# A change to a kernel

A Trainium2 kernel in raw Bass. Each change is traced through the code before it is run; then its result is given, and at the end why.

## The inputs

From the reference program:

~~~python
D_MODEL = 1024
BATCH = 1
SEQ = 2048
DEPTH = 1
DEC_BATCH = 8
DEC_SEQ = 1
PAST_LEN = 2048
PAGE_SIZE = 128
HEAD_DIM = 64
N_HEADS = 8
D_ATT = N_HEADS * HEAD_DIM
D_CONV = D_MODEL - D_ATT
D_MIX = D_ATT + D_CONV
DILATED_CFGS = ((128, 1), (512, 4), (2048, 16))
WIN_MAX = max(w for w, _ in DILATED_CFGS)
ATT_BLK = 128
CONV_W = 31
NUM_BUCKETS = 32
MAX_DISTANCE = WIN_MAX
N_GROUPS = 4
EXPERTS_PER_GROUP = 8
N_EXPERTS = N_GROUPS * EXPERTS_PER_GROUP
TOP_K = 2
D_EXPERT = 512
EXPERT_BLK = 128
EPS = 1e-6
NEG_INF = -1e30
D_IN = 3 * D_ATT + 2 * D_CONV
kernel_name = 'hybrid_dilated_attn_conformer_conv_hmoe_step'
_drawn_inputs = setup_inputs
def setup_inputs(seed: int = 0) -> dict:
    key = jax.random.key(seed)
    ks = jax.random.split(key, 26)
    nrm = lambda k, s, sc: jax.random.normal(k, s, jnp.float32) * sc
    D = D_MODEL
    return {
        'x_prompt': nrm(ks[0], (BATCH, SEQ, D), 1.0),
        'x_sample': nrm(ks[1], (DEC_BATCH, DEC_SEQ, D), 1.0),
        'cache_k': nrm(ks[2], (DEPTH, DEC_BATCH, WIN_MAX, N_HEADS, HEAD_DIM), 1.0),
        'cache_v': nrm(ks[3], (DEPTH, DEC_BATCH, WIN_MAX, N_HEADS, HEAD_DIM), 1.0),
        'state_conv': nrm(ks[4], (DEPTH, DEC_BATCH, CONV_W - 1, D_CONV), 0.5),
        'c_prompt': nrm(ks[5], (BATCH, D), 1.0),
        'c_sample': nrm(ks[6], (DEC_BATCH, D), 1.0),
        'rel_bias': nrm(ks[7], (NUM_BUCKETS, N_HEADS), 0.1),
        'w_ada': nrm(ks[8], (DEPTH, D, 6 * D), 0.5 * D ** -0.5),
        'b_ada': nrm(ks[9], (DEPTH, 6 * D), 0.01),
        'g_norm1': 1.0 + nrm(ks[10], (DEPTH, D), 0.01),
        'w_in': nrm(ks[11], (DEPTH, D, D_IN), D ** -0.5),
        'conv_w': nrm(ks[12], (DEPTH, CONV_W, D_CONV), CONV_W ** -0.5),
        'conv_b': nrm(ks[13], (DEPTH, D_CONV), 0.01),
        'ln_g': 1.0 + nrm(ks[14], (DEPTH, D_CONV), 0.01),
        'ln_b': nrm(ks[15], (DEPTH, D_CONV), 0.01),
        'w_out': nrm(ks[16], (DEPTH, D_MIX, D), D_MIX ** -0.5),
        'g_norm2': 1.0 + nrm(ks[17], (DEPTH, D), 0.01),
        'w_router_group': nrm(ks[18], (DEPTH, D, N_GROUPS), D ** -0.5),
        'b_router_group': nrm(ks[19], (DEPTH, N_GROUPS), 0.01),
        'w_router_expert': nrm(ks[20], (DEPTH, D, N_EXPERTS), D ** -0.5),
        'b_router_expert': nrm(ks[21], (DEPTH, N_EXPERTS), 0.01),
        'w_expert_gate': nrm(ks[22], (DEPTH, N_EXPERTS, D, D_EXPERT), D ** -0.5),
        'w_expert_up': nrm(ks[23], (DEPTH, N_EXPERTS, D, D_EXPERT), D ** -0.5),
        'w_expert_down': nrm(ks[24], (DEPTH, N_EXPERTS, D_EXPERT, D), D_EXPERT ** -0.5),
        'g_final': 1.0 + nrm(ks[25], (D,), 0.01),
    }
def setup_inputs(seed=0):
    import zlib
    import numpy as np
    out = dict(_drawn_inputs(seed))
    spreads = {}
    factors = {'rel_bias': 8.0,
     'b_ada': 3.798,
     'g_norm1': 5.799,
     'conv_b': 8.0,
     'ln_g': 8.0,
     'ln_b': 8.0,
     'g_norm2': 7.69,
     'b_router_group': 8.0,
     'b_router_expert': 15.304,
     'g_final': 32.063}
    for name, (base, spread) in spreads.items():
        noise = np.random.default_rng([zlib.crc32(name.encode()), seed]).standard_normal(out[name].shape)
        drawn = base * np.exp(spread * noise) if base else spread * noise
        out[name] = jnp.asarray(drawn.astype(out[name].dtype))
    for name, factor in factors.items():
        out[name] = (out[name] * factor).astype(out[name].dtype)
    return out
~~~

## The kernel

This version passes the check below. Parts that the changes do not touch are left out, as marked.

~~~python
from contextlib import ExitStack
import math
import numpy as np
import concourse.bass as bass
import concourse.mybir as mybir
from concourse.alu_op_type import AluOpType as ALU
F32 = mybir.dt.float32
F32R = mybir.dt.float32r
I32 = mybir.dt.int32
U32 = mybir.dt.uint32
ACT = mybir.ActivationFunctionType
AX = mybir.AxisListType
ds = bass.ds
P = 128
SEQ = 2048
DEC = 8
D = 1024
KD = D // P
HEADS = 8
DH = 64
DATT = HEADS * DH
DCONV = D - DATT
KC = DCONV // P
# ... lines 24 to 29 left out
GROUPS = 4
PER = 8
NEXP = GROUPS * PER
# ... lines 33 to 36 left out
TILES = SEQ // P
# ... lines 38 to 46 left out
MOD_FIRST = 2 * D // 512
def t5_bucket(dist):
    n = np.maximum(np.asarray(dist), 0)
    half = BUCKETS // 2
# ... lines 51 to 106 left out
def decoder_step(nc, t, const_at, stop_after=99):
    with ExitStack() as whole:
# ... lines 109 to 111 left out
        def const(name, rows=P):
            n, w = const_at[name]
            return K[0:rows, n:n + w]
# ... lines 115 to 137 left out
        with ExitStack() as both:
# ... lines 139 to 156 left out
            state["rows"] = [both.enter_context(nc.sbuf_tensor(f"O{n}", [P, DATT], F32)) for n in range(2)]
# ... lines 158 to 187 left out
    def sem(name):
        mine.append(nc.alloc_semaphore(name))
        return mine[-1]
# ... lines 191 to 202 left out
def setup_and_projection(nc, t, dr, const, K, const_at, state):
# ... lines 204 to 209 left out
    with ExitStack() as ctx:
        def sb(name, shape, dt=F32):
            return ctx.enter_context(nc.sbuf_tensor(name, shape, dt))
        def ps(name, shape):
            return ctx.enter_context(nc.psum_tensor(name, shape, F32))
        sem = stage_semaphores(nc, ctx)
# ... lines 216 to 220 left out
        SSQ, MS, RSTD, SSQD, MSD, RSTDD = (STATS[:, n:n + 1] for n in range(6))
# ... lines 222 to 243 left out
        ident_in, c_in, rb_in, band_in, b_in, g_in, taps_in = (sem(f"{x}_in") for x in ("ident", "c", "rb", "band", "ada_b", "g1", "taps"))
# ... lines 245 to 277 left out
        with nc.Block() as block:
            @block.sync
            def _(sp):
# ... lines 281 to 285 left out
                for s in range(ADA + 4 * CHUNKS):
# ... lines 287 to 293 left out
                    else:
                        n, ks = quarter(s)
# ... lines 296 to 391 left out
            def _(act):
# ... lines 393 to 398 left out
                nc.scalar.copy(CT[:], TP[:, :, 0:32]).then_inc(ct_ready, 1)
# ... lines 400 to 410 left out
                for b in range(3):
                    nc.scalar.copy(VE[b], PJ[0:HEADS, b, 0:VEC]).then_inc(vec_ready, 1)
                nc.scalar.copy(state["decbias"][:], PJ[0:DEC * HEADS, 3, 0:3 * P + 3]).then_inc(bias_taken, 1)
                def upper(s):
                    n, ks = quarter(s)
                    act.wait_ge(ring_in[s % 4], s // 4 * 16 + 16)
                    nc.scalar.copy(WH[:, n, ks], RING[:, s % 4]).then_inc(hi_ready, 1)
# ... lines 418 to 428 left out
                def take_turned(tile):
# ... lines 430 to 432 left out
                    for half in range(2):
                        ks = slice(half * KD // 2, (half + 1) * KD // 2)
                        nc.scalar.copy(HTH[:, ks], TP[:, ks]).then_inc(hth_ready, 1)
                def take_glu(tile):
# ... lines 437 to 441 left out
                    for c in range(KC):
                        nc.scalar.copy(GEXT[:, c, slot_of(tile, c)], GT[:, c]).then_inc(ext_ready, 1)
# ... lines 444 to 464 left out
                nc.scalar.copy(HT, TP[:, 0:2]).then_inc(ht_ready, 1)
                squares(0, P)
                act.wait_ge(taps_psum, 1)
                nc.scalar.copy(taps, GT[:, :, 0:TAPS + 1]).then_inc(taps_ready, 1)
                act.wait_ge(gain_ready, 1)
                nc.scalar.copy(SHIFT.rearrange("p (n q c) -> p n q c", n=2, q=4), picked_rows(0)).then_inc(shift_ready, 1)
# ... lines 471 to 492 left out
            def _(dve):
# ... lines 494 to 519 left out
                def lower_chunk(n, parts=range(4)):
                    for k in parts:
                        s = ADA + 4 * n + k
                        dve.wait_ge(hi_ready, s - ADA + 1)
                        ks = quarter(s)[1]
                        nc.vector.tensor_tensor(WL[:, n, ks], RING[:, s % 4], WH[:, n, ks], ALU.subtract).then_inc(lo_ready, 1)
# ... lines 526 to 532 left out
                def rest_of_turned(tile):
                    for half in range(2):
                        ks = slice(half * KD // 2, (half + 1) * KD // 2)
                        dve.wait_ge(hth_ready, 2 * tile + half + 1)
                        nc.vector.tensor_tensor(HTL[:, ks], TP[:, ks], HTH[:, ks], ALU.subtract).then_inc(htl_ready, 1)
# ... lines 538 to 541 left out
                def convolved(tile):
                    dve.wait_ge(ext_ready, KC * (tile + 1))
# ... lines 544 to 588 left out
            def _(pe):
# ... lines 590 to 592 left out
                    mm = nc.tensor.transpose(TP[:, k, 0:32], CN[:, k * P:(k + 1) * P], const("ident", 32)[:, 0:32])
# ... lines 594 to 615 left out
                    mm = nc.tensor.transpose(GT[:, c, 0:TAPS + 1], CW[:, c * P:(c + 1) * P], const("ident")[0:TAPS + 1, 0:TAPS + 1])
# ... lines 617 to 625 left out
                    mm = nc.tensor.transpose(TP[:, n], XQ[:, n], const("ident"))
# ... lines 627 to 649 left out
                        mm = nc.tensor.transpose(TP[:, k], H[:, k * P:(k + 1) * P], const("ident"))
                    mm.then_inc(h_turned, 1)
                def turn_glu(tile):
                    pe.wait_ge(glu_ready, tile + 1)
                    if tile:
                        pe.wait_ge(ext_ready, KC * tile)
# ... lines 656 to 659 left out
                        mm = nc.tensor.transpose(GT[:, c], SIG[:, c * P:(c + 1) * P], const("ident"))
# ... lines 661 to 707 left out
def prompt_attention(nc, t, dr, const, state):
# ... lines 709 to 737 left out
    def rounds(engine, body, spans=((0, 0), (1, 2), (3, 3), (4, 7), (8, 8), (9, 10), (11, 11))):
# ... lines 739 to 747 left out
    def wait(engine, signal, value):
        if not (isinstance(value, int) and value <= 0):
            engine.wait_ge(signal, value)
    with ExitStack() as ctx:
        def sb(name, shape, dt=F32):
            return ctx.enter_context(nc.sbuf_tensor(name, shape, dt))
        def ps(name, shape):
            return ctx.enter_context(nc.psum_tensor(name, shape, F32))
        sem = stage_semaphores(nc, ctx)
# ... lines 757 to 807 left out
        with nc.Block() as block:
            @block.sync
            def _(sp):
# ... lines 811 to 821 left out
                def free(g, signal, value):
                    wait(sp, signal, value)
# ... lines 824 to 867 left out
            def _(pool):
# ... lines 869 to 884 left out
                for at in range(BLOCKS - 4):
                    r, n1 = place(at)
                    store(Round(at // 4, at % 4, at // 4), branch(at), r, n1 * P)
                    if at == 30:
                        pool.wait_ge(conv_step, KC * CONV)
# ... lines 890 to 897 left out
                pool.wait_ge(conv_out, 16 * KC)
# ... lines 899 to 901 left out
            def _(dve):
                def convolve(first, last):
                    for x in range(first, min(last, KC * CONV)):
# ... lines 905 to 910 left out
                        elif j == 1:
                            wait(dve, conv_step, 2 * CONV * n)
# ... lines 913 to 926 left out
                def maxima(g):
                    b, wide = branch(g.at), keys(g.at) * P
                    ml = ML[g.q]
                    wait(dve, ml_out[g.q], 16 * g.first if g.fixed else g.step * 16)
                    for hh in range(2):
                        dve.wait_ge(s_done, g.count(0, 2, hh + 1))
                        wait(dve, exp_done, g.count(1, 2, hh + 1))
# ... lines 934 to 974 left out
            def _(act):
                def take_qk(g, back):
                    act.wait_ge(q_turned, g.count(back, 1, 1))
                    nc.scalar.copy(QT[(g.q - back) % 2][:], XP[:]).then_inc(qt_ready, 1)
                    act.wait_ge(k_turned, g.count(back, 1, 1))
                    nc.scalar.copy(KT[:, :, (g.q - back) % 4], TB[0][:]).then_inc(kt_ready, 1)
                def take_rows(g, back):
# ... lines 982 to 985 left out
                    elif g.fixed:
                        wait(act, o_out[n], 16 * ((g.at - back) // 2))
                    else:
                        act.wait_ge(o_out[n], g.step * 32 + 16 * ((g.q - back) // 2))
                    nc.scalar.copy(O[n][:], XP[:].rearrange("p a b -> p (a b)")).then_inc(o_taken, 1)
                def take_probs(g, back):
                    if keys(g.at - back) == 2:
                        for u in range(2):
                            act.wait_ge(wide_turned, g.among(True, back, 4, u + 1))
                            nc.scalar.copy(PTS[:, u], TB[u][:]).then_inc(wide_first, 1)
# ... lines 996 to 1009 left out
                def ahead(g):
# ... lines 1011 to 1013 left out
                    for n, at in enumerate((14, 34)):
                        if g == at:
                            if n:
                                act.wait_ge(conv_out, 16 * KC)
                            act.dma_start(QB[n], dr["dec"][0:1, 4 * n:4 * n + 4].to_broadcast([P, 4, DATT])).then_inc(dq_in[n], 16)
                    for x, at, products in ((0, 33, 0), (1, 35, 0), (2, 36, 0), (3, 40, 8), (4, 41, 8), (5, 42, 8), (6, 43, 8),
                                            (7, 47, 16), (8, 47, 16)):
                        if g == at:
                            if x < 2:
                                act.wait_ge(mx_done, 8 * (x + 1) * 4 * SEGMENT)
                            elif x == 2:
                                act.wait_ge(conv_out, 16 * KC)
                            else:
                                act.wait_ge(dec_products, products)
                            col, ks = (MOD_FIRST + x // 2) * 512, slice(x % 2 * KD // 2, (x % 2 + 1) * KD // 2)
                            act.dma_start(state["ada"][x], t["w_ada"][0].rearrange("(k p) n -> p k n", p=P)[:, ks, col:col + 512]).then_inc(state["ada_in"][x], 16)
# ... lines 1030 to 1054 left out
            def _(pe):
# ... lines 1056 to 1062 left out
                        mm = nc.tensor.transpose(XP[:, h], QN[q % 2][:, h * P:(h + 1) * P], const("ident"))
# ... lines 1064 to 1071 left out
                        mm = nc.tensor.transpose(TB[0][:, h], KN[q % 2][:, h * P:(h + 1) * P], const("ident"))
                    mm.then_inc(k_turned, 1)
                def scores(g):
# ... lines 1075 to 1077 left out
                    for hh in range(2):
                        wait(pe, nm_ready, g.count(1, 2, hh + 1))
# ... lines 1080 to 1094 left out
                        mm = nc.tensor.transpose(XP[:, h], OTS[:, h], const("ident"))
# ... lines 1096 to 1101 left out
                        mm = nc.tensor.transpose(TB[u % 2][:, n], PR[head // HH][:, head % HH, k * P:(k + 1) * P], const("ident"))
                    mm.then_inc(wide_turned if nk == 2 else narrow_turned, 1)
                def probs_taken(g, back, u):
                    if keys(g.at - back) == 1:
                        pe.wait_ge(narrow_taken, g.among(False, back, 2, u + 1))
                    elif u < 2:
# ... lines 1108 to 1110 left out
                def values(g, back, u):
                    nk, q = keys(g.at - back), (g.q - back) % 4
                    if u == 0:
                        step = (g.at - back) // 4 if g.fixed else None
                        pe.wait_ge(v_in[q], 16 * step + 16 if g.fixed else g.step * 16 + 16 * ((g.q - back) // 4 + 1))
                        wait(pe, ot_taken, g.count(back))
# ... lines 1117 to 1180 left out
def decode_mixers(nc, t, dr, const, const_at, state):
    TS = TAPS - 1
    KEYS = 3 * P
    BH = DEC * HEADS
    CV, SC, dv_in = state["dec_v"], state["dec_sums"], state["dec_in"][2]
    with ExitStack() as ctx:
        def sb(name, shape, dt=F32):
            return ctx.enter_context(nc.sbuf_tensor(name, shape, dt))
        def ps(name, shape):
            return ctx.enter_context(nc.psum_tensor(name, shape, F32))
        sem = stage_semaphores(nc, ctx)
# ... lines 1192 to 1210 left out
        STP, PTP, CP = ps("STP", [BH, 3, P]), ps("PTP", [P, 3, BH]), ps("CP", [DEC, DCONV])
        OD = [ps(f"OD{g}", [P, DATT]) for g in range(2)]
        SMALL = ps("SMALLD", [BH, HEADS])
        N0P, P8P, AT = SMALL[:, 0:1], SMALL[0:DEC], CP
        MP = [ps(f"MPD{p}", [P, P]) for p in range(2)]
# ... lines 1216 to 1222 left out
        with nc.Block() as block:
# ... lines 1224 to 1254 left out
            def _(act):
                def take_modulation(chunks):
                    for n in chunks:
                        act.wait_ge(mod_in_psum, n + 1)
                        nc.scalar.copy(MO[:, n], MP[n % 2][:]).then_inc(mod_ready, 1)
# ... lines 1260 to 1266 left out
                nc.scalar.copy(N0[:], N0P).then_inc(new_there, 1)
# ... lines 1268 to 1271 left out
                nc.scalar.copy(P8[:], P8P).then_inc(p8_ready, 1)
# ... lines 1273 to 1280 left out
            def _(dve):
# ... lines 1282 to 1313 left out
                nc.vector.tensor_tensor(CVN[:], CP[:], CVN[:], ALU.add).then_inc(cstep, 1)
# ... lines 1315 to 1337 left out
            def _(pe):
# ... lines 1339 to 1354 left out
                for n in range(3):
                    mm = nc.tensor.transpose(STP[:, n], SC[:, n], const("ident"))
# ... lines 1357 to 1362 left out
                for n in range(3):
                    mm = nc.tensor.transpose(PTP[:, n], SS[:, n * P:(n + 1) * P], const("ident")[0:BH, 0:BH])
# ... lines 1365 to 1368 left out
                for n in range(2):
                    mm = nc.tensor.matmul(CP[:], const("tapsum", 4 * TS)[:, n * DEC:(n + 1) * DEC], ST[:, n], start=n == 0, stop=n == 1)
# ... lines 1371 to 1384 left out
def output_projection_and_routing(nc, t, dr, const, const_at, state):
# ... lines 1386 to 1392 left out
    def there(tile, last=TILES):
        return not isinstance(tile, int) or 0 <= tile <= last
    def wait(engine, signal, value):
        if not (isinstance(value, int) and value <= 0):
            engine.wait_ge(signal, value)
    def rows_of(tile):
        return DEC if isinstance(tile, int) and tile == TILES else P
    def which_of(tile):
        return 1 if isinstance(tile, int) and tile == TILES else 0
    with ExitStack() as ctx:
        def sb(name, shape, dt=F32):
            return ctx.enter_context(nc.sbuf_tensor(name, shape, dt))
        def ps(name, shape):
            return ctx.enter_context(nc.psum_tensor(name, shape, F32))
        sem = stage_semaphores(nc, ctx)
        NR = GROUPS + NEXP
# ... lines 1409 to 1415 stand in the diff
        MIX = sb("MIX", [P, D])
        sb("MIX_PAD", [P, P // 4])
        MTH, MTL = sb("MT_H", [P, KD, P], F32R), sb("MT_L", [P, KD, P], F32R)
        HA = KD // 2
# ... lines 1420 to 1422 left out
        X2, SQ, SSQ, MS, RSTD, H2, H2T = sb("X2", [P, D]), sb("SQ3", [P, D]), sb("SSQ3", [P, 1]), sb("MS3", [P, 1]), sb("RSTD3", [P, 1]), sb("H2", [P, D]), sb("H2T", [P, KD, P])
        LOG, G8, GM, GI, GF, NG = sb("LOG", [P, NR]), sb("G8", [P, 8]), sb("GM", [P, 8]), sb("GI", [P, 8], U32), sb("GF", [P, 1]), sb("NG", [P, 1])
        GE, ZG, OG, LS, L8, V8, I8, I2 = (sb("GE", [P, GROUPS]), sb("ZG", [P, 1]), sb("OG", [P, GROUPS]), sb("LS", [P, GROUPS, PER]), sb("L8", [P, PER]),
# ... lines 1426 to 1432 left out
        BR = sb("BR", [P, NR])
        FULL, SMALL1, INDEX = (sb(x, [P, NEXP]) for x in ("FULLS", "SMALL1", "RUNINDEX"))
        SUMS = [sb(f"SUMS{n}", [P, 2, 2 * NEXP]) for n in range(2)]
        HEADS_ = sb("RUNHEADS", [P, NEXP + 1])
# ... lines 1437 to 1444 stand in the diff
        astep, exp_b, att_ready, conv_turned, bn_done, ln_rs, y_norm, th_ready = (
            sem("astep"), sem("exp_b"), sem("att_ready"), sem("conv_turned"), sem("bn_done"), sem("ln_rs"), sem("y_norm"), sem("th3_ready"))
        mix_turned, proj_done, x2_half, x2_ready, ssq_ready, rstd_half, rstd_ready, h2_half, h2_ready = (
            sem("mix_turned"), sem("proj_done"), sem("x2_half"), sem("x2_ready"), sem("ssq3_ready"), sem("rstd3_half"), sem("rstd3_ready"), sem("h2_half"), sem("h2_ready"))
        h2_turned, h2t_ready, logits_done, rstep, gmax_ready, group_exp, gap_ready, gap_exp, picked, rank_done, counted, slot_ready = (
            sem("h2_turned"), sem("h2t_ready"), sem("logits_done"), sem("rstep"), sem("gmax_ready"), sem("group_exp"), sem("gap_ready"), sem("gap_exp"), sem("picked"),
            sem("rank_done"), sem("counted"), sem("slot_ready"))
        att_half, cstep, w_done, kstep = sem("att_half"), sem("choose_step"), sem("w_done"), sem("rank_step")
# ... lines 1453 to 1455 left out
        with nc.Block() as block:
            @block.sync
            def _(sp):
# ... lines 1459 to 1467 left out
                def first_expert(name, n):
# ... lines 1469 to 1471 left out
                    for half in range(2):
                        ks = slice(half * KD // 2, half * KD // 2 + KD // 2)
                        sp.dma_start(dst[:, ks], w[:, ks]).then_inc(state["first_in"][n][half], 16)
                def round_(i):
# ... lines 1476 to 1480 left out
                    if there(i - 1):
                        sp.wait_ge(x2_ready, i * 16)
                        n = rows_of(i - 1)
                        sp.dma_start(dr["x2"][ds(behind, n)], X2[0:n]).then_inc(x2_out, 16)
                    if there(i + 2, TILES - 1):
                        wait(sp, conv_turned, taken)
# ... lines 1487 to 1493 left out
                    if there(i - 1):
                        sp.wait_ge(h2_ready, i)
                        n = rows_of(i - 1)
                        sp.dma_start(dr["h2"][ds(behind, n)], H2[0:n]).then_inc(h2_out, 16)
                    if there(i + 2, TILES - 1):
                        wait(sp, att_ready, taken)
# ... lines 1500 to 1506 stand in the diff
                        first_expert("w_expert_gate", 0)
                    if isinstance(i, int) and i == TILES - 1:
                        first_expert("w_expert_up", 1)
                load(0, 0)
# ... lines 1511 to 1516 left out
            def _(pool):
                pool.iota(state["token"][:], [[P, ALLT]], base=0, channel_multiplier=1).then_inc(preset, 1)
                pool.memset(CNT[:], 0.0).then_inc(preset, 1)
                pool.memset(G8[:], -3e38).then_inc(preset, 1)
# ... lines 1521 to 1526 stand in the diff
                    pool.wait_ge(ln_rs, i * 4 + 1)
                    wait(pool, y_norm, i)
                    pool.tensor_tensor(RS[:], VE[:], const("neghalf"), ALU.pow).then_inc(ln_rs, 1)
                    pool.wait_ge(ln_rs, i * 4 + 2)
# ... lines 1531 to 1548 left out
                def place(i, rows):
                    wait(pool, slot_out, i * 32)
# ... lines 1551 to 1555 left out
                    pool.tensor_copy(column("rank", i), R2[:, None, :]).then_inc(rank_kept, 1)
# ... lines 1557 to 1567 left out
                def round_(i):
                    if there(i - 1):
                        add_rows(i - 1, rows_of(i - 1))
                    if there(i - 3):
                        keep_weight(i - 3)
                    if there(i - 1):
                        scale(i - 1)
                    if there(i + 1, TILES - 1):
                        normalise(i + 1)
                    if there(i - 3):
                        place(i - 3, rows_of(i - 3))
                    if there(i - 2):
# ... lines 1580 to 1590 left out
            def _(act):
# ... lines 1592 to 1594 left out
                def take_att(i):
# ... lines 1596 to 1598 left out
                    nc.scalar.copy(MTH[:, 0:HA], TPS[:, 0:HA]).then_inc(att_hi, 1)
                def take_conv(i):
                    if isinstance(i, int) and i == DECT:
                        nc.scalar.copy(MTH[:, HA:], TPS[:, HA:]).then_inc(conv_hi, 1)
# ... lines 1603 to 1606 left out
                    for c in range(KC):
                        nc.scalar.activation(TH[:, c], TPS[:, HA + c], ACT.Tanh, scale=LNH[:, 0, c:c + 1], bias=LNH[:, 1, c:c + 1])
                        ins = nc.scalar.activation(YT[:, c], TPS[:, HA + c], ACT.Identity, scale=LN[:, 0, c:c + 1], bias=LN[:, 1, c:c + 1])
                    ins.then_inc(th_ready, 1)
                def take_swish(i):
                    act.wait_ge(swished, i + 1)
                    nc.scalar.copy(MTH[:, HA:], YT[:]).then_inc(conv_hi, 1)
                def upper(k):
                    act.wait_ge(wo_in[k // 2], 16)
                    nc.scalar.activation(WOH[:, k], WO[:, k], ACT.Copy, scale=1.0 if k < HA else 0.5).then_inc(w_hi_ready, 1)
                def squares(i, rows):
                    act.wait_ge(x2_ready, i * 16 + 16)
                    nc.scalar.activation(SQ[0:rows], X2[0:rows], ACT.Square, scale=D ** -0.5, accum_out=SSQ[0:rows]).then_inc(ssq_ready, 1)
# ... lines 1620 to 1625 stand in the diff
                    act.wait_ge(gap_ready, i + 1)
                    nc.scalar.activation(EV[:], DV[:], ACT.Exp).then_inc(gap_exp, 1)
                act.dma_start(CC[:], dr["conv"].rearrange("(c p) s -> p c s", p=P)[:, :, 0:P]).then_inc(cc_in, 16)
                with nc.allow_non_contiguous_dma(reason="a channel of the norm's gain and bias to each partition"):
                    act.dma_start(LN[:, 0], t["ln_g"].rearrange("o (c p) -> p (o c)", p=P)).then_inc(ln_in, 16)
                    act.dma_start(LN[:, 1], t["ln_b"].rearrange("o (c p) -> p (o c)", p=P)).then_inc(ln_in, 16)
                act.sem_inc(x2_out, 16)
                act.sem_inc(h2_out, 16)
                def conv_norm(i):
                    act.wait_ge(ln_rs, i * 4 + 4)
                    wait(act, mix_turned, i)
                    nc.scalar.activation(MIX[:, DATT:], CP[:].rearrange("p c t -> p (c t)"), ACT.Identity, scale=RS[:], bias=NMR[:]).then_inc(y_norm, 1)
                def round_(i):
                    if there(i - 1):
                        take_h2(i - 1)
                    if isinstance(i, int) and i == -1:
                        for k in range(HA):
# ... lines 1643 to 1648 stand in the diff
                            upper(k)
                    if there(i):
                        squares(i, rows_of(i))
                    if there(i + 1, TILES - 1):
                        take_swish(i + 1)
                    if there(i - 1):
                        route_exps(i - 1)
                    if there(i + 2, TILES - 1):
# ... lines 1657 to 1662 left out
            def _(dve):
# ... lines 1664 to 1687 left out
                def moments(i):
                    dve.wait_ge(conv_turned, i + 1)
                    nc.vector.bn_stats(BS[:], CP[:].rearrange("p c t -> p (c t)")).then_inc(bn_done, 1)
                    dve.wait_ge(bn_done, i * 2 + 1)
                    nc.vector.memset(PAUSE[:], 0.0)
                    nc.vector.bn_aggr(MV[:], BS[:]).then_inc(bn_done, 1)
                def att_rest(i):
                    dve.wait_ge(att_hi, i + 1)
                    nc.vector.tensor_tensor(MTL[:, 0:HA], TPS[:, 0:HA], MTH[:, 0:HA], ALU.subtract).then_inc(att_lo, 1)
                def swish(i):
                    if isinstance(i, int) and i == DECT:
                        return
                    dve.wait_ge(th_ready, i + 1)
                    stt(YT[:], TH[:], 1.0, YT[:], ALU.add, ALU.mult).then_inc(swished, 1)
                def conv_rest(i):
                    src = TPS[:, HA:] if isinstance(i, int) and i == DECT else YT[:]
# ... lines 1704 to 1708 left out
                def gated(i, rows, which):
                    dve.wait_ge(proj_done, i + 1)
                    dve.wait_ge(x2_out, i * 16 + 16)
                    wait(dve, h2_half, i)
                    nc.vector.tensor_tensor(X2[0:rows], OP[0:rows], GATE[0:rows, which], ALU.mult).then_inc(x2_half, 1)
# ... lines 1714 to 1716 left out
                def norm(i, rows, which):
                    dve.wait_ge(rstd_ready, i + 1)
                    dve.wait_ge(h2_out, i * 16 + 16)
                    wait(dve, h2_turned, i)
                    stt(H2[0:rows], X2[0:rows], RSTD[0:rows], GAIN[0:rows, which], ALU.mult, ALU.mult).then_inc(h2_half, 1)
                def take_logits(i):
                    dve.wait_ge(logits_done, i + 1)
                    wait(dve, rank_done, i)
                    if isinstance(i, int) and i == 0:
                        dve.wait_ge(bias_in, 32)
                    nc.vector.tensor_tensor(LOG[:], LP[:], BR[:], ALU.add).then_inc(logits_taken, 1)
                RST = 9
                def route(i):
# ... lines 1730 to 1735 left out
                    step(nc.vector.tensor_copy(G8[:, 0:GROUPS], LOG[:, 0:GROUPS]))
# ... lines 1737 to 1741 left out
                    step(nc.vector.tensor_scalar(OG[:], const("iota")[:, 0:GROUPS], GF[:], None, ALU.is_equal))
                    step(nc.vector.tensor_tensor(LS[:], LOG[:, GROUPS:].rearrange("p (g e) -> p g e", e=PER), OG[:, :, None].to_broadcast([P, GROUPS, PER]), ALU.mult))
# ... lines 1744 to 1749 left out
                def choose(i):
                    nc.vector.tensor_copy(I2[:], I8[:, 0:2]).then_inc(cstep, 1)
                    dve.wait_ge(cstep, i * 5 + 1)
                    wait(dve, expert_kept, i)
                    stt(EID[:], GF[:].to_broadcast([P, 2]), float(PER), I2[:], ALU.mult, ALU.add).then_inc(cstep, 1)
                    dve.wait_ge(cstep, i * 5 + 2)
                    nc.vector.tensor_tensor(OH[:], const("iota")[:, None, :].to_broadcast([P, 2, NEXP]), EID[:, :, None].to_broadcast([P, 2, NEXP]), ALU.is_equal).then_inc(cstep, 1)
                    dve.wait_ge(cstep, i * 5 + 3)
                    nc.vector.tensor_tensor(A[:], OH[:, 0], OH[:, 1], ALU.add).then_inc(picked, 1)
                def weigh(i):
                    dve.wait_ge(gap_exp, i + 1)
                    wait(dve, weight_kept, i)
# ... lines 1762 to 1766 left out
                def rank(i, rows):
                    dve.wait_ge(rank_done, i + 1)
                    nc.vector.tensor_tensor(CNT[0:rows], CNT[0:rows], A[0:rows], ALU.add).then_inc(counted, 1)
                    nc.vector.tensor_tensor(RSEL[:], OH[:], RP[:, None, :].to_broadcast([P, 2, NEXP]), ALU.mult).then_inc(kstep, 1)
                    dve.wait_ge(kstep, i * 2 + 1)
                    wait(dve, rank_kept, i)
                    nc.vector.tensor_reduce(R2[:], RSEL[:], AX.X, ALU.add).then_inc(kstep, 1)
                    dve.wait_ge(kstep, i * 2 + 2)
                    wait(dve, slot_copied, i)
                    stt(SLOT[:], EID[:], float(CAP), R2[:], ALU.mult, ALU.add).then_inc(slot_ready, 1)
                    dve.wait_ge(counted, i + 1)
# ... lines 1778 to 1810 left out
                    dve.wait_ge(table_ready, 1)
                def round_(i):
                    if there(i - 1):
                        gated(i - 1, rows_of(i - 1), which_of(i - 1))
                    if there(i - 3):
# ... lines 1816 to 1842 stand in the diff
                    if there(i + 1, TILES - 1):
                        branches(i + 1)
                    if there(i - 1):
                        shifted(i - 1, rows_of(i - 1), which_of(i - 1))
                    if there(i + 1, TILES - 1):
                        branch_shares(i + 1)
                        wait(dve, mix_turned, i + 1)
                        attended(i + 1)
                    if isinstance(i, int) and i == -1:
                        dve.wait_ge(ln_in, 32)
                        nc.vector.tensor_scalar(LNH[:], LN[:], 0.5, None, ALU.mult).then_inc(lnh_ready, 1)
# ... lines 1854 to 1857 left out
                nc.vector.tensor_copy(state["count"][:], NP_[:]).then_inc(count_ready, 1)
# ... lines 1859 to 1862 left out
            def _(pe):
                def turn_conv(i):
# ... lines 1865 to 1867 left out
                    for c in range(KC):
                        mm = nc.tensor.transpose(CP[:, c], CC[:, c], const("ident"))
                    mm.then_inc(conv_turned, 1)
                def turn_mix(i, dec=False):
# ... lines 1872 to 1882 left out
                    for k in range(KD):
                        mm = nc.tensor.transpose(TPS[:, k], MIX[:, k * P:(k + 1) * P], const("ident"))
                    mm.then_inc(mix_turned, 1)
                def project(i):
# ... lines 1887 to 1889 left out
                    def products(x, w, ks, start=False, stop=False):
                        for n in range(D // 512):
                            for k in ks:
                                mm = nc.tensor.matmul(OP[:, n * 512:(n + 1) * 512], x[:, k], w[:, k, n * 512:(n + 1) * 512],
                                                      start=start and k == ks[0], stop=stop and k == ks[-1])
                        return mm
                    for ks, hi, lo in ((range(HA), att_hi, att_lo), (range(HA, KD), conv_hi, conv_lo)):
                        pe.wait_ge(hi, i + 1)
# ... lines 1898 to 1903 stand in the diff
                            pe.wait_ge(w_lo_ready, ks[-1] + 1)
                        mm = products(MTH, WOL, ks, stop=ks[0] == HA)
# ... lines 1906 to 1911 stand in the diff
                def logits(i):
# ... lines 1913 to 1923 stand in the diff
                        pe.wait_ge(counted, i)
                        pe.wait_ge(kstep, i * 2)
                    nc.tensor.matmul(RP[:], const("before", rows), A[0:rows], start=True, stop=False)
                    nc.tensor.matmul(RP[:], const("ones"), CNT[:], start=False, stop=True).then_inc(rank_done, 1)
# ... lines 1928 to 1933 stand in the diff
                        ranks(i - 2, rows_of(i - 2))
                    if isinstance(i, int) and i == -1:
                        turn_mix(0)
                    if there(i + 2, TILES - 1):
                        turn_conv(i + 2)
                    if there(i + 1) and not (isinstance(i, int) and i == -1):
                        turn_mix(i + 1, dec=isinstance(i, int) and i + 1 == DECT)
                    if there(i - 1):
# ... lines 1942 to 1945 left out
                pe.wait_ge(kstep, ALLT * 2)
                nc.tensor.matmul(NP_[:], const("ones"), CNT[:], start=True, stop=True).then_inc(count_psum, 1)
def experts(nc, t, dr, const, state):
    T = SMALL_ROWS
    with ExitStack() as ctx:
        def sb(name, shape, dt=F32):
            return ctx.enter_context(nc.sbuf_tensor(name, shape, dt))
        def ps(name, shape):
            return ctx.enter_context(nc.psum_tensor(name, shape, F32))
        sem = stage_semaphores(nc, ctx)
# ... lines 1956 to 1959 left out
        S, G, GH, GL, Y = sb("SE", [P, DEXP]), sb("GE5", [P, DEXP]), sb("GH", [P, KF, P], F32R), sb("GL", [P, KF, P], F32R), sb("YE", [P, D])
# ... lines 1961 to 1967 left out
        XP, AP_, BP, GP, YP = ps("XP", [P, KD, P]), ps("AE", [P, DEXP]), ps("BE5", [P, DEXP]), [ps(f"GP{half}", [P, 2, P]) for half in range(2)], ps("YP", [P, D])
# ... lines 1969 to 1984 left out
        def destinations(dve):
# ... lines 1986 to 1995 left out
            then(nc.vector.scalar_tensor_tensor(out=state["dest"][:].rearrange("p t n -> p (t n)"), in0=BASE[:], scalar=float(T),
                                                in1=state["rank"][:].rearrange("p t n -> p (t n)"), op0=ALU.mult, op1=ALU.add))
# ... lines 1998 to 2011 left out
        with nc.Block() as block:
# ... lines 2013 to 2086 left out
            def _(act):
# ... lines 2088 to 2093 left out
                def take_x(b):
                    act.wait_ge(x_turned, b + 2)
                    nc.scalar.copy(XH[:], XP[:]).then_inc(xh_ready, 1)
                def upper(n, e):
                    for half in range(2):
                        act.wait_ge(come[n][half], e * 16 + 16)
                        cols = slice(half * HALF, half * HALF + HALF)
                        nc.scalar.copy(HI[n][:, cols], raw[n][:, cols]).then_inc(hi_ready[n], 1)
# ... lines 2102 to 2104 left out
                def take_small(n):
# ... lines 2106 to 2109 left out
                    nc.scalar.copy(XS[:], XPS).then_inc(sx_ready, 1)
                def small(e, n, meanwhile=None):
# ... lines 2112 to 2115 left out
                    nc.scalar.copy(GTS[:].rearrange("p k t -> p (k t)"), GPS).then_inc(sgt_ready, 1)
# ... lines 2117 to 2121 left out
                    nc.scalar.copy(YS[:], YPS).then_inc(sy_taken, 1)
# ... lines 2123 to 2126 left out
                def block_(b, n, split):
# ... lines 2128 to 2131 left out
                    for half in range(2):
                        act.wait_ge(g_turned, b * 2 + half + 3)
                        nc.scalar.copy(GH[:, half * 2:half * 2 + 2], GP[half][:]).then_inc(gh_ready, 1)
# ... lines 2135 to 2137 left out
                    for half in range(2):
                        act.wait_ge(y_done, b * 2 + half + 3)
                        nc.scalar.copy(Y[:, half * 512:half * 512 + 512], YP[:, half * 512:half * 512 + 512]).then_inc(y_taken, 1)
# ... lines 2141 to 2218 left out
            def _(pe):
                for s, n in ((x_turned, 1), (a_done, 1), (b_done, 1), (g_turned, 2), (y_done, 2), (sx_turned, 1)):
                    pe.sem_inc(s, n)
                def turn_x(ks):
                    for k in ks:
                        mm = nc.tensor.transpose(XP[:, k], XG[:, k * P:(k + 1) * P], const("ident"))
                    return mm
                def turn_g(half):
                    for n in range(2):
                        k = half * 2 + n
                        mm = nc.tensor.transpose(GP[half][:, n], G[:, k * P:(k + 1) * P], const("ident"))
# ... lines 2230 to 2254 left out
                        mm = nc.tensor.transpose(XPS[:, k], (XG0 if first else XGS)[:, k * P:(k + 1) * P], const("ident")[0:T, 0:T])
                    mm.then_inc(first_turned if first else sx_turned, 1)
                def turn_small_g(n):
                    pe.wait_ge(sg_ready, n + 1)
                    nc.tensor.transpose(GPS, GS[:], const("ident")).then_inc(sg_turned, 1)
# ... lines 2260 to 2341 left out
def combine_and_normalise(nc, t, dr, const, state):
    with ExitStack() as ctx:
        def sb(name, shape, dt=F32):
            return ctx.enter_context(nc.sbuf_tensor(name, shape, dt))
        def ps(name, shape):
            return ctx.enter_context(nc.psum_tensor(name, shape, F32))
        sem = stage_semaphores(nc, ctx)
# ... lines 2349 to 2356 left out
        SSQ, MS, RSTD = sb("SSQ6", [P, 2]), sb("MS6", [P, 2]), sb("RSTD6", [P, 2])
# ... lines 2358 to 2363 left out
        def rows_of(n):
            return DEC if ORDER[n] == DECT else P
# ... lines 2366 to 2372 left out
        with nc.Block() as block:
            @block.sync
            def _(sp):
                def store(n):
                    sp.wait_ge(out_ready, n + 1)
                    dst = t["y_sample"] if ORDER[n] == DECT else t["y_prompt"][ORDER[n] * P:ORDER[n] * P + P]
                    sp.dma_start(dst, OUT[0:rows_of(n), n % OUTS]).then_inc(out_out[n % OUTS], 16)
                def load(n):
                    dst, come = x_of(n)
                    sp.dma_start(dst, dr["x2"][ORDER[n] * P:ORDER[n] * P + rows_of(n)]).then_inc(come, 16)
# ... lines 2383 to 2393 left out
            def _(pool):
                def fetch(n):
                    if n >= DEEP:
                        pool.wait_ge(summed, n + 1 - DEEP)
                    for which, (y, come) in enumerate(((Y1, y1_in), (Y2, y2_in))):
                        rows = state["dest"][0:rows_of(n), ORDER[n], which:which + 1]
                        pool.indirect_dma_start(y[0:rows_of(n), n % DEEP], None, dr["y"], bass.IndirectOffsetOnAxis(ap=rows, axis=0)).then_inc(come[n % DEEP], 16)
# ... lines 2401 to 2504 left out
~~~

## The check

Each version is built for the chip and then run in the instruction-level simulator with its race detector on. The run must end, and the outputs must be finite and agree with the reference within bounds. A version can fail by a data race, a semaphore race, a deadlock, NaN or inf, wrong values, a read of memory that it has not written, or a refusal by the build. The simulator fills memory that was never written with NaN and refuses most reads of bytes that still belong to an earlier tile.

## Change 1, to the kernel above

~~~diff
--- before.py
+++ after.py
@@ -1409,7 +1409,7 @@
         WO = state["wide"][:].rearrange("p (k n) -> p k n", n=D)
         WOH, WOL = sb("WO_H", [P, KD, D], F32R), sb("WO_L", [P, KD, D], F32R)
         GATE, GAIN, SHIFT, G2 = sb("GATE2", [P, 2, D]), sb("GAIN2", [P, 2, D]), sb("SHIFT2", [P, 2, D]), sb("G2", [P, D])
-        LN, LNH, WR = sb("LN", [P, 2, KC]), sb("LNH", [P, 2, KC]), sb("WR", [P, KD, NR])
+        LN, LNH, WR = sb("LN", [P, 2, KC]), sb("LNH", [P, 2, KC]), sb("WR", [P, KD, P // 2])
         NB, ST, CC = sb("NB", [P, 3, DATT]), sb("STAT", [P, 3, 2 * HEADS]), sb("CC", [P, KC, P])
         BM, BE, BW, BT, BD, BRC = (sb("BM", [P, HEADS]), sb("BE", [P, 3, HEADS]), sb("BW", [P, 3, HEADS]), sb("BT", [P, 3, HEADS]), sb("BD", [P, HEADS]), sb("BRC", [P, HEADS]))
         BS, MV, VE, RS, YT, TH = sb("BS3", [P, 6]), sb("MV3", [P, 2]), sb("VE3", [P, 1]), sb("RS3", [P, 1]), sb("YT3", [P, KC, P]), sb("TH3", [P, KC, P])
@@ -1437,8 +1437,10 @@
         table_step, table_ready = sem("table_step"), sem("table_ready")
         norows_set, norows_out = sem("norows_set"), sem("norows_out")
         tok_ready = sem("tok_ready")
+        FOLD, LTS = sb("FOLD", [P, NR]), sb("LTS", [P, P])
         CP, TPS, HPS, OP, SMALL = ps("CP3", [P, KC, P]), ps("TPS3", [P, KD, P]), ps("HPS3", [P, KD, P]), ps("OP3", [P, D]), ps("SMALL", [P, NR + 2 * NEXP])
-        LP, RP, NP_ = SMALL[:, 0:NR], SMALL[:, NR:NR + NEXP], SMALL[:, NR + NEXP:]
+        LTP, LP, RP, NP_ = HPS[:, 0], SMALL[:, 0:NR], SMALL[:, NR:NR + NEXP], SMALL[:, NR + NEXP:]
+        parts_done, parts_taken = sem("logit_parts_done"), sem("logit_parts_taken")
         weights_in, mods_in, gain_ready, preset = sem("w3_in"), sem("mods3_in"), sem("gain3_ready"), sem("preset")
         ln_in, bias_in = sem("ln3_in"), sem("router_bias_in")
         br_in, cc_in = sem("br_in"), sem("cc_in")
@@ -1500,7 +1502,7 @@
                         load(i + 2, ahead)
                     if isinstance(i, int) and i == -1:
                         sp.dma_start(WR[:, :, 0:GROUPS], t["w_router_group"][0].rearrange("(k p) n -> p k n", p=P)).then_inc(weights_in, 16)
-                        sp.dma_start(WR[:, :, GROUPS:], t["w_router_expert"][0].rearrange("(k p) n -> p k n", p=P)).then_inc(weights_in, 16)
+                        sp.dma_start(WR[:, :, GROUPS:NR], t["w_router_expert"][0].rearrange("(k p) n -> p k n", p=P)).then_inc(weights_in, 16)
                         sp.dma_start(BR[:, 0:GROUPS], t["b_router_group"].to_broadcast([P, GROUPS])).then_inc(bias_in, 16)
                         sp.dma_start(BR[:, GROUPS:], t["b_router_expert"].to_broadcast([P, NEXP])).then_inc(bias_in, 16)
                     if isinstance(i, int) and i == TILES - 2:
@@ -1521,6 +1523,8 @@
                 pool.memset(NOROWS[:], 0.0).then_inc(norows_set, 1)
                 for n in range(2):
                     pool.memset(SUMS[n][:], 0.0).then_inc(preset, 1)
+                pool.memset(WR[:, :, NR:], 0.0).then_inc(preset, 1)
+                pool.tensor_tensor(FOLD[:], const("ident")[:, 0:NR], const("ident")[:, P // 2:P // 2 + NR], ALU.add).then_inc(preset, 1)
                 def normalise(i):
                     pool.wait_ge(bn_done, i * 2 + 2)
                     pool.tensor_tensor(VE[:], MV[:, 1:2], const("eps"), ALU.add).then_inc(ln_rs, 1)
@@ -1620,6 +1624,10 @@
                 def take_h2(i):
                     act.wait_ge(h2_turned, i + 1)
                     nc.scalar.copy(H2T[:], HPS[:]).then_inc(h2t_ready, 1)
+                def take_parts(i):
+                    act.wait_ge(parts_done, i + 1)
+                    wait(act, logits_done, i)
+                    nc.scalar.copy(LTS[:], LTP).then_inc(parts_taken, 1)
                 def route_exps(i):
                     act.wait_ge(gmax_ready, i + 1)
                     nc.scalar.activation(GE[:], LOG[:, 0:GROUPS], ACT.Exp, bias=NG[:], scale=1.0, accum_out=ZG[:]).then_inc(group_exp, 1)
@@ -1643,6 +1651,9 @@
                             upper(k)
                     if there(i + 1):
                         take_att(i + 1)
+                    if there(i - 1):
+                        take_parts(i - 1)
+                    if there(i + 1):
                         take_conv(i + 1)
                     if isinstance(i, int) and i == -1:
                         for k in range(HA, KD):
@@ -1816,27 +1827,29 @@
                         weigh(i - 3)
                     if there(i):
                         att_rest(i)
+                    if there(i - 3):
+                        rank(i - 3, rows_of(i - 3))
+                    if there(i + 1, TILES - 1) and not (isinstance(i, int) and i < 0):
+                        moments(i + 1)
+                    if there(i):
+                        swish(i)
                     if there(i - 2):
                         take_logits(i - 2)
                         route(i - 2)
-                    if there(i):
-                        swish(i)
-                    if there(i - 3):
-                        rank(i - 3, rows_of(i - 3))
-                    if there(i - 2):
-                        choose(i - 2)
                     if isinstance(i, int) and i == 0:
                         for k in range(HA, KD):
                             lower(k)
                     if there(i):
                         conv_rest(i)
+                    if there(i - 2):
+                        choose(i - 2)
                     if isinstance(i, int) and i == 0:
                         dve.wait_ge(mods_in, 16 * 7)
                         stt(GAIN[:, 0], GAIN[:, 0], 1.0, G2[:], ALU.add, ALU.mult).then_inc(gain_ready, 1)
                         stt(GAIN[0:DEC, 1], GAIN[0:DEC, 1], 1.0, G2[0:DEC], ALU.add, ALU.mult).then_inc(gain_ready, 1)
                         dve.wait_ge(gain_ready, 2)
-                        dve.wait_ge(preset, 5)
-                    if there(i + 1, TILES - 1):
+                        dve.wait_ge(preset, 7)
+                    if isinstance(i, int) and i < 0:
                         moments(i + 1)
                     if there(i - 1):
                         norm(i - 1, rows_of(i - 1), which_of(i - 1))
@@ -1898,6 +1911,8 @@
                         if first:
                             pe.wait_ge(w_hi_ready, ks[-1] + 1)
                         products(MTH, WOH, ks, start=ks[0] == 0)
+                        if ks[0] == 0 and there(i - 2):
+                            fold(i - 2)
                         pe.wait_ge(lo, i + 1)
                         products(MTL, WOH, ks)
                         if first:
@@ -1906,6 +1921,7 @@
                     mm.then_inc(proj_done, 1)
                 def turn_h2(i):
                     pe.wait_ge(h2_ready, i + 1)
+                    wait(pe, parts_taken, i)
                     for k in range(KD):
                         mm = nc.tensor.transpose(HPS[:, k], H2[:, k * P:(k + 1) * P], const("ident"))
                     mm.then_inc(h2_turned, 1)
@@ -1913,11 +1929,16 @@
                     pe.wait_ge(h2t_ready, i + 1)
                     if isinstance(i, int) and i == 0:
                         pe.wait_ge(weights_in, 32)
+                        pe.wait_ge(preset, 7)
+                    for k in range(KD):
+                        half = k % 2 * (P // 2)
+                        mm = nc.tensor.matmul(LTP[half:half + P // 2], WR[:, k], H2T[:, k], start=k < 2, stop=k >= KD - 2)
+                    mm.then_inc(parts_done, 1)
+                def fold(i):
+                    pe.wait_ge(parts_taken, i + 1)
                     wait(pe, logits_taken, i)
-                    wait(pe, kstep, i * 2 - 2)
-                    for k in range(KD):
-                        mm = nc.tensor.matmul(LP[:], H2T[:, k], WR[:, k], start=k == 0, stop=k == KD - 1)
-                    mm.then_inc(logits_done, 1)
+                    wait(pe, kstep, i * 2)
+                    nc.tensor.matmul(LP, LTS[:], FOLD[:], start=True, stop=True).then_inc(logits_done, 1)
                 def ranks(i, rows):
                     pe.wait_ge(picked, i + 1)
                     if not (isinstance(i, int) and i == 0):
@@ -1928,6 +1949,8 @@
                 def round_(i):
                     if there(i):
                         project(i)
+                    elif there(i - 2):
+                        fold(i - 2)
                     if there(i - 1):
                         turn_h2(i - 1)
                     if there(i - 2):
~~~

### Trace

1. Hunks in order.
- `WR` widens from [128, 8, 36] to [128, 8, 64].
- New SBUF `FOLD` [128, 36] and `LTS` [128, 128]; `LTP = HPS[:, 0]` aliases the first 128 columns of `HPS`; new semaphores `parts_done`, `parts_taken`.
- The expert-router DMA writes `WR[:, :, 4:36]`.
- Pool adds a memset of `WR[:, :, 36:64]` and builds `FOLD`, each incrementing `preset`.
- ScalarE gains `take_parts`, which copies `LTP` to `LTS`; round i calls it for tile i-1 between `take_att` and `take_conv`.
- The DVE round is reordered: `rank(i-3)`, `moments(i+1)`, `swish`, `take_logits/route(i-2)`, `conv_rest`, `choose(i-2)`; the `preset` wait goes from 5 to 7.
- `project(i)` calls `fold(i-2)` after the first `products`.
- `turn_h2` waits on `parts_taken >= i`.
- `logits` writes two halves of `LTP`; `fold` writes `LP` and takes over the waits on `logits_taken` and `kstep`.
- The PE round calls `fold(i-2)` directly when `project` is absent.

2. Is the arithmetic right? For k = 0..7, `half` is 0, 64, 0, 64 and so on. `lhsT = WR[:, k]` is [128, 64], `rhs = H2T[:, k]` is [128, 128], and the output is [64, 128]. Partitions 0-63 sum k = 0, 2, 4, 6 and partitions 64-127 sum the odd k. `start=k < 2` opens both groups. The Trainium skill, "PSUM — Partial Sum Buffer", says a first matmul clears bits only on the quadrants it writes and that groups in different quadrants of one bank are independent, so k = 1 leaves the partial of k = 0 alone. `FOLD[p, n]` is 1 at p = n and at p = 64 + n. Hence `LP[t, n] = LTS[n, t] + LTS[64 + n, t]`, the whole sum. Rows 36-63 and 100-127 come from zeroed `WR` columns and are finite. An output start at partition 64 is a legal column tile, and all 128 partitions of `LTP` are written before the copy.

3. Does `preset` reach 7? The printed increments are iota, `CNT`, `G8` and two `SUMS`, which makes 5; `NOROWS` uses `norows_set`. Two more make 7, the total, so the wait is met only when all have completed. `pe.wait_ge(preset, 7)` in `logits(0)` precedes the first read of `WR` and, through `parts_done` and `parts_taken`, of `FOLD`. The DMAs write columns 0-35 and the memset 36-63, which are disjoint. The Pool operands are all SBUF. Who orders the load of `K` before Pool's read of `ident` is left out; earlier stages already read it.

4. The `HPS` alias, per tile j. `turn_h2(j)` writes both banks; `take_h2(j)` reads after `h2_turned >= j+1`; `logits(j)` overwrites `HPS[:, 0]` after `h2t_ready >= j+1`; `take_parts(j)` reads after `parts_done >= j+1`; `turn_h2(j+1)` waits for `parts_taken >= j+1`. For j = 0, 8 and 15 the values are 1, 9 and 16, each naming the copy just before. `H2T` is rewritten by `take_h2(j+1)` after `h2_turned >= j+2`, whose transposes follow `logits(j)` on the PE, where matmuls complete in program order. `LTS` is rewritten after `logits_done >= j+1`, which `fold(j)` raises. The chain closes.

5. Is `fold` called once per tile? `project(2)` to `project(16)` give `fold(0)` to `fold(14)`. Rounds 17 and 18 take the `elif` and give `fold(15)` and `fold(16)`. Rounds -1, 0 and 1 have no tile i-2. That makes 17 increments of `logits_done`. The fold sits inside the open `OP` accumulation, but `OP` has its own two banks and `LP` lies in `SMALL`. The PSUM total stays 1+2+2+2+1 = 8 banks.

6. The `SMALL` bank holds `LP`, `RP` and `NP_`, with PE writers `fold`, `ranks` and DVE readers `take_logits`, `rank`. For tile j:
- `fold(j)` against `take_logits(j-1)`: `logits_taken >= j`.
- `fold(j)` against the `RP` read in `rank(j-1)`: that read raises `kstep` to 2j-1 and the reduce to 2j; the wait is for 2j (j = 1: 2; j = 16: 32).
- `fold(j)` against `rank(j)`: ordered by `logits_done`, `picked`, `rank_done`.
- `take_logits(j)` against `ranks(j-1)`: `rank_done >= j`.
- `ranks(j)` against `take_logits(j)`: it waits for `picked >= j+1`, raised later on DVE in `choose(j)` behind semaphore steps.
`fold`'s `start=True` clears the bank's bits, but the `RP` pair is issued back to back and starts its own group. No two engines meet in that bank.

7. Does the stricter `kstep` wait form a cycle? `fold(i-2)` in PE round i needs `rank(i-3)`, in DVE round i. Ahead of it stand `gated(i-1)` (`proj_done >= i`, PE round i-1), `weigh(i-3)` (`gap_exp`, an earlier ScalarE round) and `att_rest(i)` (`att_hi`, ScalarE round i-1). `rank(i-3)` needs `rank_done >= i-2`, from PE round i-1. It also waits on `rank_kept` and `slot_copied` for tile i-4, from Pool's previous round. All precede. This is why `rank` had to move ahead of `take_logits`, which now depends on the fold.

8. The remaining dependencies within round i. `moments(i+1)` needs `turn_conv(i+1)` of PE round i-1. `swish(i)` needs `take_conv(i)` of ScalarE round i-1, which follows `take_parts(i-2)`; that needs `logits(i-2)` and `fold(i-3)`, both in PE round i-1 or earlier if `logits(i-1)` is the call under the final `there(i - 1)`; those lines are left out. `fold(i-2)` needs the same `take_parts(i-2)`. `project(i)` then waits for `conv_hi` and `conv_lo`: `take_swish(i)` follows `swish(i)`, and `conv_rest(i)` follows `route(i-2)`, which follows the fold already issued. `turn_h2(i-1)` needs `norm` and `shifted` later in DVE round i and `take_parts(i-2)`. `ranks(i-2)` needs `choose(i-2)`, whose waits concern tile i-3. Every edge points backwards at i = 2, 9 and 18.

9. The moved `moments`. Round -1 runs `moments(0)` at the old place; rounds 0-14 run `moments(1)` to `moments(15)` early, 16 in all, so `bn_done` counts are unchanged. It rewrites `BS` and `MV`, and Pool's `normalise(i)` reads `MV`. `swish(i)` no longer precedes it, so the guard is `conv_turned >= i+2`, raised by `turn_conv(i+1)`, which overwrites `CP` and therefore has to follow `conv_norm(i)`; its waits are left out. A second printed chain exists: `att_rest(i)` precedes `moments(i+1)` and waits for `att_hi >= i+1`; `take_att(i)` copies the result of `turn_mix(i)`, which reads `MIX[:, DATT:]` from `conv_norm(i)`, which waits for `ln_rs >= 4i+4`, the end of `normalise(i)`. So `MV` has been read by then.

10. `choose(i-2)` now follows `conv_rest(i)`. It rewrites `OH`, `EID` and `A`, read by `rank(i-3)` earlier in the same round, with `route`'s steps between, and `A` is read by `ranks(i-3)`, which `rank(i-3)` waited for. Its read of `I8` still follows its writer in `route(i-2)`. `CNT` was preset before `rank(0)` in round 3 by the wait in round 0.

11. Space: `WR` grows 896 bytes per partition, `FOLD` 144, `LTS` 512, about 1.5 KiB; the stage total cannot be formed from the printed lines.

12. No printed line yields a fault. The riskiest new access is the reuse of the first `HPS` bank for the logit parts, closed by `wait(pe, parts_taken, i)` in `turn_h2` and by `h2t_ready` in `logits`; next is the `SMALL` bank, closed by `wait(pe, kstep, i * 2)`. Residual risk lies in the unprinted waits and in space. The forecast is a pass.

Verdict before the run: it passes the check (chance of passing: 77 in 100).

### Result

The version passed the check. It also gave the right result on a Trainium2 chip.

## Why change 1 passed

A near version failed with a data race:

~~~text
PsumBankConflict: PSUM bank conflict (core 0): DVE READ(SMALL) and the earlier PE WRITE(SMALL) both use PSUM bank 7, partitions 0-31, and nothing orders them: the earlier instruction is PE instruction #5172 and engine DVE is only synchronized with PE instructions through #5165.
Prior Instruction I-12280 :  PE Matmult out=[dt.float32@SMALL_set:[[228, 64], [1, 128]]] in=[dt.float32@H2T_set+768:[[1024, 128], [1, 128]], dt.float32@WR_set+384:[[512, 128], [1, 64]]] start_tensor_calc=False stop_tensor_calc=True tile_size=(128, 64) tile_position=(0, 0) 
[cut]
~~~

From that version to this one:

~~~diff
--- before.py
+++ after.py
@@ -1439,6 +1439,6 @@
         tok_ready = sem("tok_ready")
         FOLD, LTS = sb("FOLD", [P, NR]), sb("LTS", [P, P])
-        CP, TPS, HPS, OP, SMALL = ps("CP3", [P, KC, P]), ps("TPS3", [P, KD, P]), ps("HPS3", [P, KD, P]), ps("OP3", [P, D]), ps("SMALL", [P, P + NR + 2 * NEXP])
-        LTP, LP, RP, NP_ = SMALL[:, 0:P], SMALL[:, P:P + NR], SMALL[:, P + NR:P + NR + NEXP], SMALL[:, P + NR + NEXP:]
+        CP, TPS, HPS, OP, SMALL = ps("CP3", [P, KC, P]), ps("TPS3", [P, KD, P]), ps("HPS3", [P, KD, P]), ps("OP3", [P, D]), ps("SMALL", [P, NR + 2 * NEXP])
+        LTP, LP, RP, NP_ = HPS[:, 0], SMALL[:, 0:NR], SMALL[:, NR:NR + NEXP], SMALL[:, NR + NEXP:]
         parts_done, parts_taken = sem("logit_parts_done"), sem("logit_parts_taken")
         weights_in, mods_in, gain_ready, preset = sem("w3_in"), sem("mods3_in"), sem("gain3_ready"), sem("preset")
@@ -1922,4 +1922,5 @@
                 def turn_h2(i):
                     pe.wait_ge(h2_ready, i + 1)
+                    wait(pe, parts_taken, i)
                     for k in range(KD):
                         mm = nc.tensor.transpose(HPS[:, k], H2[:, k * P:(k + 1) * P], const("ident"))
@@ -1930,5 +1931,4 @@
                         pe.wait_ge(weights_in, 32)
                         pe.wait_ge(preset, 7)
-                    wait(pe, parts_taken, i)
                     for k in range(KD):
                         half = k % 2 * (P // 2)
@@ -1938,5 +1938,5 @@
                     pe.wait_ge(parts_taken, i + 1)
                     wait(pe, logits_taken, i)
-                    wait(pe, kstep, i * 2 - 2)
+                    wait(pe, kstep, i * 2)
                     nc.tensor.matmul(LP, LTS[:], FOLD[:], start=True, stop=True).then_inc(logits_done, 1)
                 def ranks(i, rows):
~~~

The rule is the bank rule of the Trainium skill, "PSUM — Partial Sum Buffer": two engines in one bank and 32-partition quadrant need a semaphore between them, even on disjoint columns. The change adds a PE output, the logit parts, and its bank decides the case.

The near version placed it at `LTP = SMALL[:, 0:P]`, in the bank of `LP` and `RP` (128 + 36 + 64 = 228 columns, the row step in the message). The named matmul has the `H2T` offset 768 = 6 × 128 and the `WR` offset 384 = 6 × 64, so it is k = 6 of `logits`, on partitions 0-63. There `logits` waited on `parts_taken`, which covers ScalarE, and on no DVE semaphore. The DVE reader is cut from the message; it is likely the `RP` read in `rank`, which waits on `rank_done` only, while `take_logits` is covered through `logits_done`.

`LTP = HPS[:, 0]` moves these writes to a bank that no printed DVE line reads. `h2t_ready` in `logits` and `wait(pe, parts_taken, i)` in `turn_h2` order PE against ScalarE there. In `SMALL`, `wait(pe, kstep, i * 2)` puts `fold(i)` behind the `RP` read in `rank(i-1)`; the weaker wait with the new alias is not run.

The trace in hindsight. The forecast was right. Steps 4 and 6 decided it: they closed the `HPS` alias through `h2t_ready` and `parts_taken`, and listed five PE and DVE pairs in `SMALL`, the bank where the near version raced; step 6 left out `ranks` against `rank` and the final matmul into `NP_` with its copy. 

Step 3 rested on the unprinted load of `K`. Step 5 took rounds 17 and 18 from unprinted loop bounds. Step 8 guessed where `logits` is called. Step 9 leaned on unprinted waits in `turn_conv`, `turn_mix` and `take_att`. Step 11 could form no total. The run settles the space, the absence of a cycle and those orderings for the checker; the chip run gave the right result.

To carry over. When a change gives a matmul a new PSUM destination, list every ScalarE and VectorE access to that bank and quadrant, neighbouring columns included, and find the semaphore that orders each one against the write in both directions.
